# A change to a kernel

A Trainium2 kernel in raw Bass. Each change is traced through the code before it is run; then its result is given, and at the end why.

## The inputs

From the reference program:

~~~python
D_MODEL = 1024
BATCH = 1
SEQ = 2048
DEPTH = 1
DEC_BATCH = 8
DEC_SEQ = 8
PAST_LEN = 4096
PAGE_SIZE = 128
HEAD_DIM = 64
N_HEADS = D_MODEL // HEAD_DIM
SWA_HEADS = N_HEADS // 2
GDN_HEADS = N_HEADS - SWA_HEADS
SWA_KV_HEADS = 2
GQA_GROUP = SWA_HEADS // SWA_KV_HEADS
WINDOW = 128
ATTN_SCALE = HEAD_DIM ** -0.5
GDN_DK = HEAD_DIM
GDN_DV = HEAD_DIM
CONV_W = 4
GDN_CHUNK = 64
N_GROUPS = 8
EXPERTS_PER_GROUP = 8
N_EXPERTS = N_GROUPS * EXPERTS_PER_GROUP
TOP_K_IN_GROUP = 2
D_EXPERT = D_MODEL // 4
MOE_BLOCK = 128
EPS = 1e-6
SWA_Q = SWA_HEADS * HEAD_DIM
SWA_KV = SWA_KV_HEADS * HEAD_DIM
GDN_QK = GDN_HEADS * GDN_DK
GDN_V = GDN_HEADS * GDN_DV
GDN_CONV_CH = 2 * GDN_QK + GDN_V
D_MIX = SWA_Q + GDN_V
IN_SPLITS = (SWA_Q,
             SWA_Q + SWA_KV,
             SWA_Q + 2 * SWA_KV,
             SWA_Q + 2 * SWA_KV + GDN_CONV_CH,
             SWA_Q + 2 * SWA_KV + GDN_CONV_CH + GDN_V,
             SWA_Q + 2 * SWA_KV + GDN_CONV_CH + GDN_V + GDN_HEADS)
~~~

The reference program's inputs, by name, type and shape:

~~~text
x_prompt: float32 [1, 2048, 1024]
x_sample: float32 [8, 8, 1024]
cache_swa_k: float32 [1, 8, 128, 2, 64]
cache_swa_v: float32 [1, 8, 128, 2, 64]
state_gdn_conv: float32 [1, 8, 3, 1536]
state_gdn: float32 [1, 8, 8, 64, 64]
norm_mix: float32 [1, 1024]
w_in: float32 [1, 1024, 2832]
swa_sinks: float32 [1, 8]
gdn_conv_w: float32 [1, 4, 1536]
gdn_A_log: float32 [1, 8]
gdn_dt_bias: float32 [1, 8]
gdn_norm_w: float32 [1, 64]
w_out: float32 [1, 1024, 1024]
norm_ffn: float32 [1, 1024]
w_router_group: float32 [1, 1024, 8]
b_router_group: float32 [1, 8]
w_router_expert: float32 [1, 1024, 64]
b_router_expert: float32 [1, 8, 8]
w_exp_gate: float32 [1, 64, 1024, 256]
w_exp_up: float32 [1, 64, 1024, 256]
w_exp_down: float32 [1, 64, 256, 1024]
norm_final: float32 [1024]
~~~

## The kernel

This version passes the check below. Parts that the changes do not touch are left out, as marked.

~~~python
import math
from contextlib import ExitStack
import numpy as np
import concourse.bass as bass
from concourse import mybir
F32 = mybir.dt.float32
I32 = mybir.dt.int32
U32 = mybir.dt.uint32
ALU = mybir.AluOpType
ACT = mybir.ActivationFunctionType
AX = mybir.AxisListType.X
P = 128
D = 1024
SEQ = 2048
NT = SEQ // P
ABSENT = 1 << 20
DB, DT = 8, 8
# ... lines 18 to 20 left out
H = 8
HD = 64
KVH = 2
W = 128
# ... lines 25 to 32 left out
NR = NG + NE
# ... lines 34 to 38 left out
STEPS = [2, 4, 8, 16]
BL = 32
# ... lines 41 to 46 left out
def constants():
# ... lines 48 to 53 left out
    same = (i[:, None] // DT == i[None, :] // DT)
# ... lines 55 to 71 left out
    row = np.arange(P)
    seq = 2 * np.arange(DB // 2)[None, :] + row[:, None] // HD
    key, tok = np.arange(W + NS), row % DT
    at = key[None, None, :] - W
# ... lines 76 to 99 left out
ROUTE_MIX = ROUTE["live"].stop
ROUTE_ALL = ROUTE["place0"].stop
class Chain:
    def __init__(self, eng, sem):
        self.eng, self.sem, self.base, self.n = eng, sem, 0, 0
# ... lines 105 to 114 left out
    def sb(self, name, shape, dt=F32):
        return self.enter_context(self.nc.sbuf_tensor(self.prefix + name, shape, dt))
# ... lines 117 to 148 left out
    def __init__(self, sem, n=1, short=None):
        self.sem, self.n = sem, n
        self.short = n if short is None else short
    def after(self, eng, t, k=None):
        if t >= 0:
            here = self.short if t == SAMPLES else self.n
            lost = self.n - self.short if t > SAMPLES else 0
            eng.wait_ge(self.sem, self.n * t - lost + (here if k is None else min(k, here)))
def project_in(nc, A, S):
    WK, WC, WZ, WV = H * HD, H * HD + KVH * HD, H * HD + KVH * HD + CC, 2 * H * HD + KVH * HD + CC
    WAB = WV + KVH * HD
    ST, SN = 4, SEQ // 4
# ... lines 161 to 175 left out
    with Phase(nc, "p1_") as ctx:
        sb, sem = ctx.sb, ctx.sem
        on = Once(ctx)
        two = range(2)
        def count(name, n=1):
            return Count(sem(name), n)
        w = sb("w", [P, KC, DIN])
        gain, ident, half = sb("gain", [P, D]), sb("ident", [P, P]), sb("half", [P, 2 * H])
# ... lines 184 to 209 left out
        sums = sb("sums", [P, SN])
# ... lines 211 to 226 left out
        ps = ctx.psum([P, 8, 512])
# ... lines 228 to 260 left out
        def _(sp):
            def load_x(t):
                if t >= 4:
                    turned.after(sp, t - 4 if t < 6 else t - 2)
                sp.dma_start(x_at(t)[0:n_rows(t)], rows(xp, t) if t < NT else xs).then_inc(
# ... lines 266 to 268 left out
            sp.dma_start(half[:], A["c_half"]).then_inc(on["consts_in"], 16)
            sp.dma_start(gain[:], A["norm_mix"].to_broadcast([P, D])).then_inc(on["consts_in"], 16)
            sp.dma_start(ident[:], A["c_ident"]).then_inc(on["consts_in"], 16)
# ... lines 272 to 287 left out
            sp.dma_start(log_rate[:], A["gdn_A_log"].to_broadcast([P, H])).then_inc(on["gates_in"], 16)
            sp.dma_start(shift[:], A["gdn_dt_bias"].to_broadcast([P, H])).then_inc(on["gates_in"], 16)
# ... lines 290 to 300 left out
            def store_samples():
                sp.wait_ge(on["us_ready"], 5)
                for g in range(6):
                    r = slice(g % 2 * NS, g % 2 * NS + NS)
                    for lo, hi, name, to in PIECES:
                        a, b = max(lo, 512 * g), min(hi, 512 * (g + 1))
                        if a < b:
                            src = us[r, g // 2, a - 512 * g:b - 512 * g]
                            c = slice(to + a - lo, to + b - lo)
                            dst = conv_s[:, CW - 1:, c] if name == "conv" else rows(S[name], NT, NS)[:, c]
                            sp.dma_start(dst, src).then_inc(on["us_out"], 16)
                ab_at = WAB - 512 * 5
                sp.dma_start(ab[0:NS, NT, :], us[NS:P, 2, ab_at:ab_at + 2 * H]).then_inc(on["ab_in"], 16)
# ... lines 314 to 327 left out
            def root_chain(s, step):
                if step == 0:
                    sums_kept.after(sp, s)
                    for g in range(4):
                        sp.dma_start(S["sums"][s, g], sums[32 * g:32 * g + 4]).then_inc(on["sums_out"], 16)
# ... lines 333 to 415 left out
            for b in two:
                sp.wait_ge(win_out[b], 16 * sum(3 if m == 4 else 1 for s in range(ST) for m in range(5)
                                                if win_users(s, m) % 2 == b))
                sp.wait_ge(z_out[b], 16 * NT // 2)
                sp.wait_ge(v_out[b], 16 * NT // 2)
# ... lines 421 to 423 left out
        def _(pool):
# ... lines 425 to 428 left out
            def root(t):
# ... lines 430 to 435 left out
                nc.gpsimd.tensor_tensor(rstd[b][0:r], ms[b][0:r], half[0:r, 0:1], ALU.pow).then_inc(rooted.sem, 1)
            for t in range(4):
                root(t)
            def sample_roots():
# ... lines 440 to 442 left out
                nc.gpsimd.tensor_tensor(s_root, s_root, half[0:NS], ALU.pow).then_inc(on["s_root_own"], 1)
# ... lines 444 to 460 left out
        def _(act):
# ... lines 462 to 488 left out
            def tanh(q, c):
                summed_taps.after(act, q)
                silu_done.after(act, q - 2)
                nc.scalar.activation(th[q % 2][:], y[:, c, :], ACT.Tanh, scale=0.5).then_inc(tanh_done.sem, 1)
# ... lines 493 to 502 left out
            def back(s, k):
# ... lines 504 to 527 left out
            def sample_tanh():
                act.wait_ge(on["s_summed"], 1)
                nc.scalar.activation(s_tmp, s_y, ACT.Tanh, scale=0.5).then_inc(on["s_tanh"], 1)
# ... lines 531 to 544 left out
            for s in range(ST):
                for n in range(NJ + 1):
# ... lines 547 to 584 left out
                    if n == KEEP_AT:
                        sums_done.after(act, 2 * s + 1)
                        act.wait_ge(on["sums_out"], 64 * s)
                        nc.scalar.copy(sums[:], ps[:, 6, :]).then_inc(sums_kept.sem, 1)
# ... lines 589 to 593 left out
            nc.scalar.activation(log_rate[:], log_rate[:], ACT.Exp).then_inc(on["rate_ready"], 1)
            act.wait_ge(on["abs_ready"], 1)
            nc.scalar.activation(eg, eg, ACT.Exp, scale=-1.0).then_inc(on["exps_ready"], 1)
            act.wait_ge(on["exps_ready"], 1)
            nc.scalar.activation(eg, eg, ACT.Ln, bias=1.0).then_inc(on["log_ready"], 1)
            act.wait_ge(on["soft_ready"], 1)
            nc.scalar.activation(gb[:, :, H:2 * H], eg[:, :, H:], ACT.Exp, scale=-1.0).then_inc(on["gb_ready"], 1)
        @block.vector
        def _(dve):
# ... lines 603 to 612 left out
            def convolve(s, i, c, job):
                q = 12 * s + i
                src = ext[q % 3]
# ... lines 616 to 638 left out
            def scale(s, u):
# ... lines 640 to 643 left out
            def back(s, k):
# ... lines 645 to 666 left out
            def sample_conv():
# ... lines 668 to 670 left out
                part = s_tmp.rearrange("p c (b t) -> p c b t", b=DB)
                nc.vector.tensor_tensor(out, s_ext[:, :, :, 0:DT], taps[0], ALU.mult).then_inc(on["s_taps"], 1)
                for k in range(1, CW):
                    nc.vector.tensor_tensor(part, s_ext[:, :, :, k:k + DT], taps[k], ALU.mult).then_inc(on["s_taps"], 1)
# ... lines 675 to 684 left out
            def sample_wide():
                dve.wait_ge(on["s_rooted"], 1)
                for u in (1, 0):
                    nc.vector.tensor_copy(s_wide[u], bc(s_root[:, u * H:(u + 1) * H], [NS, H, HD], 2)).then_inc(on["s_widened"], 1)
# ... lines 689 to 755 left out
        def _(pe):
# ... lines 757 to 791 left out
            def back(s, k):
# ... lines 793 to 869 left out
            tr(ps[:, 6, 0:CW * CC // P], taps_in, ident[0:CW * CC // P, 0:CW * CC // P]).then_inc(on["taps_turned"], 1)
# ... lines 871 to 916 left out
class Signal:
    def __init__(self, sem, n, ahead=1):
        self.sem, self.n, self.ahead = sem, n, ahead
    def back(self, i, d):
# ... lines 921 to 923 left out
    def part(self, i, k):
# ... lines 925 to 927 left out
def bc(ap, shape, axis):
    return ap.unsqueeze(axis).to_broadcast(shape)
# ... lines 930 to 940 left out
        self.sums, self.tops = sums[:, 0:n], cut(tops, 0, (n, NG + 1))
# ... lines 942 to 947 left out
        self.both = cut(both, 0, (n + 1, NE))
        self.bias, self.route = bias, route
    def const(self, name):
        return self.route[:, ROUTE[name]]
class Pick:
# ... lines 953 to 955 left out
        own, red, tt, c = self.own, self.red, self.eng.tensor_tensor, self.c
# ... lines 957 to 962 left out
    def shift(self, lg, shifted):
        tt, c = self.eng.tensor_tensor, self.c
        lg9 = lg.rearrange("p n (g e) -> p n g e", e=EPG)
        self.red(c.tops, lg9, ALU.max)
        tt(c.ex, lg9, bc(c.tops, [P, c.n, NG + 1, EPG], 3), ALU.subtract).then_inc(shifted, 1)
    def pick_group(self):
        own, red, tt, c = self.own, self.red, self.eng.tensor_tensor, self.c
# ... lines 970 to 977 left out
        own, red, tt, c = self.own, self.red, self.eng.tensor_tensor, self.c
# ... lines 979 to 989 left out
        own, tt, c = self.own, self.eng.tensor_tensor, self.c
# ... lines 991 to 994 left out
        own, tt, c = self.own, self.eng.tensor_tensor, self.c
# ... lines 996 to 1002 left out
        own, red, tt, c = self.own, self.red, self.eng.tensor_tensor, self.c
# ... lines 1004 to 1013 left out
    both = c.both.rearrange("p t e -> p (t e)")
    mm(out[:, 0:(n + 1) * NE], upto[:], both, start=True, stop=False)
    for d in range(1, n + 1):
        ins = mm(out[:, d * NE:(n + 1) * NE], ones[:], both[:, 0:(n + 1 - d) * NE], start=False, stop=(d == n))
    return ins
def mix_prompt(nc, A, S, O, K):
    GH, KV = H * HD, KVH * HD
    NL = len(STEPS)
    NQ, SI = NT + 1, SAMPLES
    with Phase(nc, "p3_") as ctx:
        sb, sem = ctx.sb, ctx.sem
        on = Once(ctx)
        two = range(2)
        def count(name, n=1, short=None):
            return Count(sem(name), n, short)
# ... lines 1029 to 1033 left out
        ident = K["ident"]
        upto, after, ones = (sb(n, [P, P]) for n in ("upto", "after", "ones"))
        blocks = sb("blocks", [P, NL + 2, BL])
        band, band0 = sb("band", [P, 2 * W]), sb("band0", [P, 2 * W])
# ... lines 1038 to 1043 stand in the diff
        aq = [sb(f"aq{b}", [P, 4, P]) for b in two]
        ak = [sb(f"ak{b}", [P, 2, 2 * W]) for b in two]
        av = [sb(f"av{b}", [P, 2, KVH * HD]) for b in two]
        zs = [sb(f"zs{b}", [P, H, HD]) for b in two]
        th = sb("th", [P, H, HD])
        x = sb("x", [P, D])
        gt, dec = sb("gt", [P, H, P]), sb("dec", [P, H, P])
        lt = [sb(f"lt{b}", [P, H, P]) for b in two]
        qkt = [sb(f"qkt{b}", [P, H, P]) for b in two]
        inv, turned, yc = (sb(n, [P, H, BL]) for n in ("inv", "turned", "yc"))
# ... lines 1054 to 1069 left out
        s_upto, s_after, own_seq = (sb(n, [P, k]) for n, k in (("s_upto", P), ("s_after", P), ("own_seq", DB)))
# ... lines 1071 to 1080 left out
        e_all = oo[:].rearrange("p h d -> p (h d)")[:, 0:NT * H].rearrange("p (t h) -> p t h", t=NT)
# ... lines 1082 to 1084 left out
        bias, route = keys_flat[:, 6 * NE:6 * NE + NR], keys_flat[:, 6 * NE + NR:6 * NE + NR + ROUTE_MIX]
        choices = [Choice(hi - lo, vc_flat[:, 0:360], vc_flat[:, 360:365], vc_flat[:, 365:410], vc_flat[:, 410:425],
                          vc_flat[:, 425:585], vc_flat[:, 585:745], kct_flat[:, 0:640], kct_flat[:, 640:1024], bias, route)
# ... lines 1088 to 1093 left out
        def lg_of(t):
            return lg[:, t % 10, :]
        s_prod = oo[:].rearrange("p h d -> p (h d)").rearrange("p (c m t) -> p c m t", c=2, m=4)
        ps = ctx.psum([P, 8, 512], "ps")
# ... lines 1098 to 1104 stand in the diff
        p_ready, pn_ready = count("p_ready"), count("pn_ready", 2)
        pt_act, pt_vec, state_own = count("pt_act", 2, 1), count("pt_vec", 2, 1), count("state_own", 1, 0)
        mixt_act, hsq_ready, hnt_act, lg_ready = (count(n) for n in ("mixt_act", "hsq_ready", "hnt_act", "lg_ready"))
        r_ready, r2_ready, qs_read, o_ready, state_ready, oss_ready, mix_ready = (count(n) for n in (
            "r_ready", "r2_ready", "qs_read", "o_ready", "state_ready", "oss_ready", "mix_ready"))
        lt_ready, qk_read, qkt_ready, zs_ready = (count(n) for n in ("lt_ready", "qk_read", "qkt_ready", "zs_ready"))
        yc_ready, inv_ready, turned_ready = count("yc_ready", NL, 2), count("inv_ready", NL + 1, 3), count(
# ... lines 1112 to 1118 stand in the diff
            "proj_done", 2)
# ... lines 1120 to 1127 stand in the diff
                 (gain_o[HD:P], A["gdn_norm_w"].rearrange("o (d u) -> (o d) u", u=1))]
        WEIGHTS = [(w_out[v * HD:(v + 1) * HD, 2 * a:2 * a + 2],
                    w_window[v * GH // 2:(v + 1) * GH // 2].rearrange("(j a d) n -> a d j n", a=2, d=HD)[a])
                   for v in two for a in two]
        WEIGHTS += [(w_out[:, 4:8], w_delta.rearrange("(c p) n -> p c n", p=P)),
                    (gain, A["norm_ffn"].to_broadcast([P, D])),
                    (w_route[:, :, 0:NG], A["w_router_group"][0].rearrange("(c p) n -> p c n", p=P)),
                    (w_route[:, :, NG:], A["w_router_expert"][0].rearrange("(c p) n -> p c n", p=P))]
        FIRST_IN, SECOND_IN, THIRD_IN, WEIGHTS_IN = (16 * len(x) for x in (FIRST, SECOND, THIRD, WEIGHTS))
        SMALL_S = [(s_upto, A["c_s_upto"]), (s_after, A["c_s_after"]), (own_seq, A["c_s_own"]),
# ... lines 1138 to 1142 left out
        SAMPLES_IN = 16 * len(SMALL_S)
        COPIES = []
        for name, cache, at in (("k", A["cache_swa_k"], GH), ("v", A["cache_swa_v"], GH + KV)):
# ... lines 1146 to 1153 left out
        def data(t):
            return NT if t == SI else t if t < SI else t - 1
# ... lines 1156 to 1159 left out
        def block_of(b):
            return slice(b * BL, b * BL + BL)
        def half_of(k):
            return slice((k % 2) * HD, (k % 2) * HD + HD)
# ... lines 1164 to 1167 left out
        def _(sp):
            def load(dst, src, sem):
                sp.dma_start(dst if isinstance(dst, bass.AP) else dst[:], src).then_inc(sem, 16)
# ... lines 1171 to 1199 left out
            def load_x(t):
# ... lines 1201 to 1203 left out
                else:
                    load(x, rows(A["x_prompt"][0], data(t)), x_in.sem)
# ... lines 1206 to 1219 left out
            for dst, src in COPIES:
                sp.dma_start(dst, src).then_inc(on["copied"], 16)
# ... lines 1222 to 1249 left out
        def _(pool):
            nc.gpsimd.memset(state[:], 0.0).then_inc(on["cleared"], 1)
            for b in two:
# ... lines 1253 to 1263 stand in the diff
                pool.wait_ge(on["e_ready"], 2)
                kdv_done.after(pool, t - 2)
                if t == SI:
                    pool.wait_ge(on["s_exps"], 1)
                left = es[:, H:] if t == SI else e_left[:, data(t), :]
                nc.gpsimd.tensor_tensor(kd[b][:], kv[b][:, 0], bc(left, [P, H, HD], 2), ALU.mult
                                        ).then_inc(kd_ready.sem, 1)
            def own_gates():
                pool.wait_ge(on["samples_in"], SAMPLES_IN)
                nc.gpsimd.tensor_tensor(g_own[:], bc(gates[0:NS, NT, 0:H], [NS, DB, H], 1), bc(own_seq[0:NS], [NS, DB, H], 2),
                                        ALU.mult).then_inc(on["g_own_ready"], 1)
            def sample_states():
                pool.wait_ge(on["s_products"], 1)
                pool.wait_ge(on["s_exps"], 1)
                nc.gpsimd.tensor_tensor(s_state[:], s_state[:], bc(s_gt[:], [P, H // 2, DB, HD], 3), ALU.mult
# ... lines 1279 to 1288 left out
            def output_roots(t):
# ... lines 1290 to 1292 left out
                nc.gpsimd.tensor_tensor(r8[:], ms8[:], half[:, 0:H], ALU.pow).then_inc(r8_ready.sem, 1)
            def layer_root(t):
# ... lines 1295 to 1297 left out
                nc.gpsimd.tensor_tensor(hr[:], hms[:], half[:, 0:1], ALU.pow).then_inc(hr_ready.sem, 1)
# ... lines 1299 to 1301 left out
            def red(out, src, op):
                size, tt = src.shape[-1], nc.gpsimd.tensor_tensor
                while size > 2:
# ... lines 1305 to 1312 left out
                    src = half_at
# ... lines 1314 to 1336 left out
            def send_rows(g, first, last):
# ... lines 1338 to 1340 left out
                for n in range(first, last):
                    t, k = n // 2, n % 2
                    r, at = n_rows(lo + t), ROUTE["rowid"].start + 2 * (lo + t) + k
                    pool.wait_ge(K["ids_out"], 16 * (2 * lo + n))
# ... lines 1345 to 1359 stand in the diff
                if t in SEND_AT:
                    send_rows(*SEND_AT[t])
                if t == SI:
# ... lines 1363 to 1368 left out
            layer_root(NQ - 1)
        @block.scalar
        def _(act):
# ... lines 1372 to 1384 stand in the diff
                    return
                yc_done.after(act, t)
                x_done.after(act, t, NL)
                nc.scalar.copy(yc[:].rearrange("p h e -> p (h e)"), ps[:, 0, 0:H * BL]).then_inc(far_ready.sem, 1)
            def spread_inverse(t):
# ... lines 1390 to 1392 left out
                for q in two:
                    even, odd = block_of(2 * q), block_of(2 * q + 1)
                    nc.scalar.copy(invt[b][even, :, 0:BL], turned[even])
                    nc.scalar.copy(invt[b][odd, :, BL:], turned[odd])
                x_done.after(act, t)
                for q in two:
                    even = block_of(2 * q)
# ... lines 1400 to 1404 left out
            def probabilities(t):
                nmax_ready.after(act, t)
                if t == SI:
                    for n in range(4):
                        nc.scalar.activation(s_s[:, n, :], s_s[:, n, :], ACT.Exp, bias=nm8[:, n:n + 1], accum_out=sum8[:, n:n + 1])
                    nc.scalar.activation(sm8[:, 0:4], sm8[:, 0:4], ACT.Exp).then_inc(p_ready.sem, 1)
# ... lines 1411 to 1414 left out
                nc.scalar.activation(sm8[:], sm8[:], ACT.Exp).then_inc(p_ready.sem, 1)
# ... lines 1416 to 1438 left out
            def gate_tanh(t):
# ... lines 1440 to 1442 left out
                nc.scalar.activation(th[:], zs[b][:], ACT.Tanh, scale=0.5).then_inc(th_ready.sem, 1)
# ... lines 1444 to 1461 left out
            def layer_square(t):
                h_ready.after(act, t)
                r = n_rows(t)
                act.dma_start(rows(S["h"], data(t), r), h[0:r]).then_inc(h_out.sem, 16)
# ... lines 1466 to 1469 left out
            def turned_hn(t):
                hn_ready.after(act, t)
                r = n_rows(t)
                act.dma_start(rows(S["hn"], data(t), r), hn[0:r].rearrange("p c q -> p (c q)")).then_inc(hn_out.sem, 16)
# ... lines 1474 to 1495 left out
            def exponents(g):
                act.wait_ge(on["shifted"], g + 1)
                nc.scalar.activation(choices[g].ex, choices[g].ex, ACT.Exp).then_inc(on["exps"], 1)
# ... lines 1499 to 1505 left out
            for dst, src in FIRST:
                act.dma_start(dst[:], src).then_inc(on["first_in"], 16)
            for dst, src in SECOND:
# ... lines 1509 to 1527 stand in the diff
                if t == SI:
                    sample_products()
                if back:
# ... lines 1531 to 1541 left out
                if back:
# ... lines 1543 to 1560 left out
        def _(dve):
# ... lines 1562 to 1565 left out
            def lower(t):
# ... lines 1567 to 1573 left out
                ins.then_inc(lt_ready.sem, 1)
            def query_keys(t):
                b = t % 2
                o_done.after(dve, t - 2)
                tt(odd_even(qkt[b][:]), kkqk[:, :, :, 1, :], odd_even(dec[:]), ALU.mult).then_inc(qk_read.sem, 1)
            def causal(t):
                b = t % 2
                qk_read.after(dve, t)
                if t == SI:
                    dve.wait_ge(on["samples_in"], SAMPLES_IN)
                tt(qkt[b][:], qkt[b][:], bc((s_upto if t == SI else upto)[:], [P, H, P], 1), ALU.mult).then_inc(qkt_ready.sem, 1)
# ... lines 1585 to 1590 left out
            def first_inverse(t):
# ... lines 1592 to 1595 left out
                tt(inv[:], small(0), bc(blocks[:, 0, :], [P, H, BL], 1), ALU.mult).then_inc(on["pair_own"], 1)
                dve.wait_ge(on["pair_own"], t + 1)
                tt(inv[:], inv[:], bc(blocks[:, NL + 1, :], [P, H, BL], 1), ALU.add).then_inc(inv_ready.sem, 1)
                turn(t, 1)
            def level_products(t, n):
# ... lines 1601 to 1603 left out
                tt(yc[:], small(0), bc(blocks[:, n + 1, :], [P, H, BL], 1), ALU.mult).then_inc(yc_ready.sem, 1)
# ... lines 1605 to 1610 left out
            def sample_terms():
                b = SI % 2
                scale = bc(es[0:NS, 0:H], [NS, H, HD], 2)
# ... lines 1614 to 1616 left out
                tt(r[0:NS], ps[0:NS, 4, :].rearrange("p (h d) -> p h d", h=H), scale, ALU.mult).then_inc(on["r_own"], 1)
                mix_ready.after(dve, SI - 1)
                tt(o[0:NS], ps[0:NS, 5, :].rearrange("p (h d) -> p h d", h=H), scale, ALU.mult).then_inc(qs_read.sem, 1)
# ... lines 1620 to 1631 left out
            def state_terms(t):
# ... lines 1633 to 1636 left out
                scale = bc(e_up[:, data(t), :].rearrange("p (m a) -> p a m", a=2), [P, 2, 4, HD], 3)
                qs_done.after(dve, t)
                v_done.after(dve, t - 1)
                tt(odd_even(r[:]), ksqs[:, :, 0], scale, ALU.mult).then_inc(on["r_own"], 1)
                mix_ready.after(dve, t - 1)
                tt(odd_even(o[:]), ksqs[:, :, 1], scale, ALU.mult).then_inc(qs_read.sem, 1)
# ... lines 1643 to 1645 left out
                tt(state[:], state[:], bc(gtot[:, data(t), :], [P, H // 2, HD], 2), ALU.mult).then_inc(state_own.sem, 1)
# ... lines 1647 to 1668 left out
            def output_norm(t):
                b = t % 2
                r8_ready.after(dve, t)
                tt(o[:], o[:], bc(r8[:], [P, H, HD], 2), ALU.mult).then_inc(on["norm_own"], 1)
# ... lines 1673 to 1676 left out
            def mask(t, g):
# ... lines 1678 to 1682 left out
                if t == SI:
                    if g == 0:
                        dve.wait_ge(on["samples_in"], SAMPLES_IN)
# ... lines 1686 to 1688 left out
                stt(s[:, 4 * g:4 * g + 4, :], banks.rearrange("p a (j k) -> p (a j) k", j=2), ATT,
                    bc((band if t else band0)[:], [P, 4, 2 * W], 1), ALU.mult, ALU.add).then_inc(masked.sem, 1)
# ... lines 1691 to 1729 left out
            def window_output(t):
                pv_done.after(dve, t)
                proj_done.after(dve, t - 1)
                if t == SI:
# ... lines 1734 to 1737 left out
                    ins.then_inc(swa_mixed.sem, 1)
                    return
                nc.vector.tensor_copy(mixt[:, 0:4, :], ps[:, 7, :].rearrange("p (m t) -> p m t", m=4)
                                      ).then_inc(swa_mixed.sem, 1)
            def layer_sum(t, n):
# ... lines 1743 to 1747 left out
                tt(h[:, cols], ps[:, 7 - n, :], x[:, cols], ALU.add).then_inc(h_ready.sem, 1)
# ... lines 1749 to 1775 left out
            def count_experts(g):
                lo, hi = GROUPS[g]
                c = choices[g]
                picks[g].pick_second()
                if lo <= SI < hi:
                    own(nc.vector.tensor_scalar(c.both[:, SI - lo, :], c.both[:, SI - lo, :], c.const("live"), None, ALU.mult))
# ... lines 1782 to 1789 stand in the diff
            query_keys(0)
            dve.wait_ge(on["second_in"], SECOND_IN)
            first_inverse(0)
            causal(0)
            for n in range(NL):
# ... lines 1795 to 1802 left out
            for t in range(NQ):
                front, back = t + 1 < NQ, t > 0
# ... lines 1805 to 1863 left out
                if back and front:
# ... lines 1865 to 1876 left out
            layer_norm(NQ - 1)
            turned_hn(NQ - 1)
        @block.tensor
# ... lines 1880 to 1893 stand in the diff
                             kq[b][half_of(k), k // 2].rearrange("p c t -> p (c t)"), start=True, stop=True)
                ins.then_inc(kkqk_done.sem, 1)
            def diagonal_blocks(t):
                qk_read.after(pe, t)
                lt_ready.after(pe, t)
                for k in range(H):
                    for b in range(4):
                        ins = mm(ps[block_of(b), 0, k * BL:(k + 1) * BL], lt[t % 2][block_of(b), k, block_of(b)],
                                 blocks[block_of(b), NL + 1, :], start=True, stop=True)
# ... lines 1903 to 1941 left out
            def state_products(t):
# ... lines 1943 to 1948 left out
                if t == SI:
                    pe.wait_ge(on["samples_in"], SAMPLES_IN)
# ... lines 1951 to 1962 left out
                ins.then_inc(qs_done.sem, 1)
            def turn_products():
# ... lines 1965 to 1968 left out
                ins.then_inc(qs_done.sem, 1)
# ... lines 1970 to 1980 left out
            def new_values(t, part):
# ... lines 1982 to 1999 left out
                ins.then_inc((v1_done, lv_done, v_done)[part].sem, 1)
            def state_and_output(t):
                b = t % 2
                kd_ready.after(pe, t)
                vn_ready.after(pe, t)
                for k in range(0 if t == SI else H):
                    ins = mm(ps[half_of(k), 5, (k // 2) * HD:(k // 2 + 1) * HD], kd[b][:, k, :], vn[:, k, :],
# ... lines 2007 to 2011 left out
                qkt_ready.after(pe, t)
                for k in range(H):
                    ins = mm(ps[:, 4, k * HD:(k + 1) * HD], qkt[b][:, k, :], vn[:, k, :], start=True, stop=True)
                ins.then_inc(o_done.sem, 1)
            def scores(t, g):
                b = t % 2
# ... lines 2018 to 2024 stand in the diff
                if t == SI:
                    flat = aq[b][:].rearrange("p m t -> p (m t)")
                    for d in range(4 * g, 4 * g + 4):
                        for v in two:
                            row, at = 64 * (d % 2) + 32 * v, d // 2 % 2 * (W + NS)
                            mm(ps[row:row + 32, 6 + g, at:at + W], flat[half_of(v), 32 * d:32 * d + 32], kct[half_of(v), d, :],
                               start=True, stop=True)
                            ins = mm(ps[row:row + 32, 6 + g, at + W:at + W + NS], flat[half_of(v), 32 * d:32 * d + 32],
                                     ak[b][half_of(v), 0, 0:NS], start=True, stop=True)
                    ins.then_inc(scored.sem, 1)
                    return
                for j in two:
                    for a in two:
                        ins = mm(ps[:, (4 if g else 6) + a, j * 256:(j + 1) * 256], aq[b][half_of(a), 2 * g + j, :],
                                 ak[b][half_of(a), 0 if g == a else 1, :], start=True, stop=True)
                ins.then_inc(scored.sem, 1)
# ... lines 2041 to 2097 left out
            def project(t, n, part):
# ... lines 2099 to 2104 left out
                for c in range(4 * part, 4 * part + 4):
                    ins = mm(ps[:, 7 - n, :], mixt[:, c, :], w_out[:, c, n * 512:(n + 1) * 512],
                             start=(c == 0), stop=(c == KC - 1))
                if part:
                    ins.then_inc(proj_done.sem, 1)
            def turn_hn(t):
                hn_ready.after(pe, t)
                for a in two:
                    for c in range(4):
                        ins = tr(ps[:, 4 + a, c * P:(c + 1) * P], hn[:, 4 * a + c, :], ident[:])
                    ins.then_inc(hnt_turned.sem, 1)
            def logits(t):
# ... lines 2117 to 2124 stand in the diff
                    pe.wait_ge(on["g_own_ready"], 1)
                    mm(ps[:, 7, P:P + H], s_upto[:], gates[:, NT, 0:H], start=True, stop=True)
                    mm(ps[:, 7, P + H:P + 2 * H], s_after[:], gates[:, NT, 0:H], start=True, stop=False)
                    mm(ps[:, 7, P + H:P + 2 * H], ident[:], gates[:, NT, 2 * H:], start=False, stop=True)
                    ins = mm(ps[:, 7, 2 * P:2 * P + DB * H], ones[0:NS, :], g_own[:].rearrange("p b h -> p (b h)"),
                             start=True, stop=True)
                if t in COUNT_AT:
                    pe.wait_ge(on["both_ready"], COUNT_AT[t] + 1)
                    ins = earlier(mm, ps[:, 7, P:], choices[COUNT_AT[t]], upto, ones)
# ... lines 2134 to 2154 stand in the diff
                front, back = t + 1 < NQ, t > 0
                state_products(t)
                scores(t, 0)
# ... lines 2158 to 2162 left out
                if back:
# ... lines 2164 to 2167 left out
                if back:
                    project(t - 1, 0, 0)
                new_values(t, 0)
                if back:
                    project(t - 1, 0, 1)
                if front:
                    diagonal_blocks(t + 1)
                new_values(t, 1)
# ... lines 2176 to 2181 stand in the diff
                    level_update(t + 1, 0)
                state_and_output(t)
                if front:
# ... lines 2185 to 2195 left out
                if back:
# ... lines 2197 to 2200 left out
                    sample_kdv(2)
                window_output(t)
                if front:
# ... lines 2204 to 2214 stand in the diff
                    turn_hn(t - 1)
                if front:
                    far_products(t + 1)
                if back and front:
# ... lines 2219 to 2221 left out
            h_ready.after(pe, NQ - 2)
            lg_ready.after(pe, NQ - 3)
            turn_mix(NQ - 1)
            for part in two:
                project(NQ - 1, 0, part)
            turn_hn(NQ - 2)
            for part in two:
                project(NQ - 1, 1, part)
# ... lines 2230 to 2241 left out
def moe(nc, A, S, O, K):
# ... lines 2243 to 2250 left out
    with Phase(nc, "p5_") as ctx:
        sb, sem = ctx.sb, ctx.sem
        on = Once(ctx)
# ... lines 2254 to 2259 left out
        two = range(2)
# ... lines 2261 to 2288 left out
        ident, w = K["ident"], K["w"]
        work = h_all[:].rearrange("p t d -> p (t d)")
        upto, ones, route = work[:, 6 * D:6 * D + P], work[:, 6 * D + P:6 * D + 2 * P], work[:, 7 * D:7 * D + ROUTE_ALL]
        bias = work[:, 8 * D:8 * D + NR]
# ... lines 2293 to 2320 left out
        half = sb("half", [P, 2 * H])
        ss, ms, rs = ([sb(f"{n}{c}", [P, 1]) for c in kept] for n in ("ss", "ms", "rs"))
        ps = ctx.psum([P, 8, 512])
# ... lines 2324 to 2343 left out
        def _(sp):
            for sig in signals:
                sp.sem_inc(sig.sem, sig.n * sig.ahead)
            sp.dma_start(bias[:, 0:NG], A["b_router_group"].to_broadcast([P, NG])).then_inc(on["bias_in"], 16)
# ... lines 2348 to 2351 left out
            sp.dma_start(upto, A["c_upto"]).then_inc(on["sums_in"], 16)
            sp.dma_start(ones, A["c_ones"]).then_inc(on["sums_in"], 16)
            sp.dma_start(lists, S["ids"][0:NE * PLACES].rearrange("(e b) c -> e b c", e=NE)[:, 0, :]).then_inc(on["lists_in"], 16)
            sp.dma_start(half[:], A["c_half"]).then_inc(on["tail_in"], 16)
            def load_weights(j, e, b):
                sp.wait_ge(gu_done.sem, gu_done.back(j, R))
                for t, (src, arrived) in enumerate(((wg, gate_in), (wu, up_in))):
                    sp.dma_start(w_gu[b][:, t].rearrange("p c f -> p (c f)"),
                                 src[bass.ds(e, 1)].rearrange("o (p c) f -> p (o c f)", p=P)).then_inc(arrived[b], 16)
                sp.wait_ge(down_done.sem, down_done.back(j, R))
# ... lines 2362 to 2379 left out
            with sp.Fori(NE - R, total, R) as i:
                for b in ring:
                    e = sp.value_load(owner[0:1, bass.ds(2 * (i + (b + R - NE)), 1)], min_val=0, max_val=NE - 1)
                    q = sp.value_load(owner[0:1, bass.ds(2 * (i + (b + 2 * R - NE)) + 1, 1)], min_val=0, max_val=NE * PLACES)
                    sp.wait_ge(homes_own.sem, homes_own.back(i + (b + R - NE), R))
# ... lines 2385 to 2391 left out
            sp.dma_start(h_all[:, early:NT, :], S["h"][early * P:SEQ].rearrange("(n p) d -> p n d", p=P)).then_inc(on["h_in"], 16)
            sp.dma_start(h_all[0:NS, NT, :], S["h"][SEQ:NTOK]).then_inc(on["h_in"], 16)
# ... lines 2394 to 2402 left out
            sp.dma_start(gain, A["norm_final"].unsqueeze(0).to_broadcast([P, D])).then_inc(on["tail_in"], 16)
            for t in range(2, CB):
                fetch(t)
            def store(t):
                sp.wait_ge(on["out_ready"], t + 1)
                sp.dma_start(rows(yp, t) if t < NT else ys, out[t % OB][0:n_rows(t)]).then_inc(stored[t % OB], 16)
# ... lines 2409 to 2416 left out
        def _(pool):
            def gather(j, b):
                pool.wait_ge(xt_ready.sem, xt_ready.back(j, R))
# ... lines 2420 to 2430 left out
            def gather_listed(j, b, arrived):
                ts, tt = nc.gpsimd.tensor_scalar, nc.gpsimd.tensor_tensor
                pool.wait_ge(xt_ready.sem, xt_ready.back(j, R))
                pool.wait_ge(raw_in[b], arrived)
                apart(pool, on["slots_ready"], 1)
                def step(k):
                    pool.wait_ge(step_own.sem, step_own.part(j + (-NE), k))
# ... lines 2438 to 2444 left out
                tt(none_f[:], none_f[:], spare[:, 1:2].to_broadcast([P, 4]), ALU.mult).then_inc(step_own.sem, 1)
# ... lines 2446 to 2449 left out
                tt(none_f[:], none_f[:], spare[:, 2:3].to_broadcast([P, 4]), ALU.add).then_inc(step_own.sem, 1)
# ... lines 2451 to 2509 left out
            def root(t):
# ... lines 2511 to 2514 left out
                nc.gpsimd.tensor_tensor(rs[c][0:r], ms[c][0:r], half[0:r, 0:1], ALU.pow).then_inc(on["rs_ready"], 1)
# ... lines 2516 to 2519 left out
        def _(act):
            act.wait_ge(on["shifted"], 1)
            nc.scalar.activation(last.ex, last.ex, ACT.Exp).then_inc(on["exps"], 1)
            def gate(j, b):
                act.wait_ge(gu_done.sem, gu_done.all(j))
                act.wait_ge(mid_ready.sem, mid_ready.back(j, 2))
                nc.scalar.activation(th[b], ps[:, 2 + b, 0:DE], ACT.Tanh, scale=0.5).then_inc(th_ready.sem, 1)
# ... lines 2527 to 2530 left out
            def blocks(i, first=0):
# ... lines 2532 to 2551 left out
            def weights(t):
# ... lines 2553 to 2555 left out
                for k in range(2):
                    nc.scalar.activation(diag[t % 2][k], ident[:], ACT.Copy, scale=w[:, n, k:k + 1]).then_inc(on["diag_ready"], 1)
# ... lines 2558 to 2571 left out
        def _(dve):
# ... lines 2573 to 2641 left out
            def turn_x(j, b, bx, x_count):
                dve.wait_ge(x_in[bx], x_count)
                dve.wait_ge(gu_done.sem, gu_done.back(j, 2))
                nc.vector.transpose(xt[b].rearrange("p c (g r) -> p g c r", g=4), x[bx].rearrange("p (g a c) -> p g c a", g=4, c=KC)
                                    ).then_inc(xt_ready.sem, 1)
            def gate(j, b):
                dve.wait_ge(th_ready.sem, th_ready.all(j))
                dve.wait_ge(midt_ready.sem, midt_ready.back(j, 2))
# ... lines 2650 to 2654 left out
            def evacuate_y(j, b, sent):
                dve.wait_ge(down_done.sem, down_done.part(j, 1))
                dve.wait_ge(y_out[b], sent)
                nc.vector.tensor_copy(y[b][:, 0:512], ps[:, 0 if b else 5, :]).then_inc(y_vec.sem, 1)
            def turn_mid(j, b):
                dve.wait_ge(mid_ready.sem, mid_ready.all(j))
                dve.wait_ge(down_done.sem, down_done.back(j, 2))
# ... lines 2662 to 2666 left out
            def blocks(i, first=0):
# ... lines 2668 to 2693 left out
            def scale(t):
# ... lines 2695 to 2707 left out
        def _(pe):
# ... lines 2709 to 2712 left out
            earlier(mm, ps[:, 3, :], last, upto, ones).then_inc(on["counted"], 1)
# ... lines 2714 to 2725 left out
            def gate_up(j, b, bw, arrived):
                pe.wait_ge(xt_ready.sem, xt_ready.all(j))
                pe.wait_ge(mid_ready.sem, mid_ready.back(j, 2))
# ... lines 2729 to 2733 left out
            def down(j, b, bw, arrived):
                pe.wait_ge(midt_ready.sem, midt_ready.all(j))
                pe.wait_ge(down_in[bw], arrived)
                for n in two:
                    pe.wait_ge(y_act.sem if n else y_vec.sem, y_vec.back(j, 2))
# ... lines 2739 to 2742 left out
            def blocks(i, first=0):
# ... lines 2744 to 2792 left out
def build(nc, A, O):
    S = scratch(nc)
    project_in(nc, A, S)
    with Phase(nc, "k_") as keep:
        K = {"ident": keep.sb("ident", [P, P])}
# ... lines 2798 to 2816 left out
    arrays, A, O = {}, {}, {}
# ... lines 2818 to 2823 left out
        A[name] = nc.dram_tensor(f"in_{name}", a.shape, mybir.dt.from_np(a.dtype), kind="ExternalInput").ap()
# ... lines 2825 to 2829 left out
~~~

## The check

Each version is built for the chip and then run in the instruction-level simulator with its race detector on. The run must end, and the outputs must be finite and agree with the reference within bounds. A version can fail by a data race, a semaphore race, a deadlock, NaN or inf, wrong values, a read of memory that it has not written, or a refusal by the build. The simulator fills memory that was never written with NaN and refuses most reads of bytes that still belong to an earlier tile.

## Change 1, to the kernel above

~~~diff
--- before.py
+++ after.py
@@ -1038,6 +1038,7 @@
         half = sb("half", [P, 2 * H])
         gates = sb("gates", [P, TILES, 3 * H])
         e_up, e_left = sb("e_up", [P, NT, H]), sb("e_left", [P, NT, H])
+        g_cols, g_rows, g_sum = sb("g_cols", [P, 4, NT, 2]), sb("g_rows", [P, P]), sb("g_sum", [P, NT, H])
         gtot = sb("gtot", [P, NT, H // 2])
         kq = [sb(f"kq{b}", [P, H // 2, 2, P]) for b in two]
         kv = [sb(f"kv{b}", [P, 2, H, HD]) for b in two]
@@ -1098,7 +1099,7 @@
         kq_in, kv_in, aq_in, ak_in, av_in, z_in = ([sem(f"{n}{b}_in") for b in two] for n in (
             "kq", "kv", "aq", "ak", "av", "z"))
         x_in = count("x_in", 16)
-        gt_ready, kd_ready, r8_ready, hr_ready = (count(n) for n in ("gt_ready", "kd_ready", "r8_ready", "hr_ready"))
+        kd_ready, r8_ready, hr_ready = (count(n) for n in ("kd_ready", "r8_ready", "hr_ready"))
         dec_ready, th_ready, vn1_ready, vn_ready, osq_ready = (count(n) for n in (
             "dec_ready", "th_ready", "vn1_ready", "vn_ready", "osq_ready"))
         far_ready, invt_ready = count("far_ready", 1, 0), count("invt_ready")
@@ -1112,7 +1113,8 @@
             "turned_ready", NL + 1, 3)
         masked, nmax_ready, den_ready, swa_mixed = count("masked", 2), count("nmax_ready"), count("den_ready"), count("swa_mixed")
         h_ready, hn_ready, hnt_vec = count("h_ready", 2), count("hn_ready"), count("hnt_vec")
-        scored, dsum_done, kkqk_done, qs_done = count("scored", 2), count("dsum_done", 2), count("kkqk_done"), count("qs_done")
+        scored, dsum_done, kkqk_done, qs_done = count("scored", 2), count("dsum_done"), count("kkqk_done"), count("qs_done")
+        limited = count("limited", 1, 0)
         yc_done, x_done = count("yc_done", NL + 2, 3), count("x_done", NL + 1, 2)
         v1_done, lv_done, v_done, kdv_done, o_done = (count(n) for n in ("v1_done", "lv_done", "v_done", "kdv_done", "o_done"))
         pt_turned, pv_done, mixt_turned, proj_done = count("pt_turned", 4, 2), count("pv_done"), count("mixt_turned"), count(
@@ -1120,8 +1122,8 @@
         hnt_turned, lg_done = count("hnt_turned", 2), count("lg_done")
         h_out, hn_out = count("h_out", 16), count("hn_out", 16)
         w_window, w_delta = A["w_out"][0][0:GH], A["w_out"][0][GH:]
-        FIRST = [(upto, A["c_upto"]), (after, A["c_after"]), (ones, A["c_ones"])]
-        SECOND = [(ident, A["c_ident"]), (half, A["c_half"]), (blocks, A["c_blocks"].rearrange("p (l e) -> p l e", l=NL + 2))]
+        FIRST = [(upto, A["c_upto"]), (after, A["c_after"]), (ones, A["c_ones"]), (ident, A["c_ident"])]
+        SECOND = [(half, A["c_half"]), (blocks, A["c_blocks"].rearrange("p (l e) -> p l e", l=NL + 2))]
         THIRD = [(band0, A["c_band0"]), (band, A["c_band"]),
                  (sinks_in, A["swa_sinks"].to_broadcast([P, H])),
                  (gain_o[0:HD], A["gdn_norm_w"].rearrange("o (d u) -> (o d) u", u=1)),
@@ -1253,11 +1255,10 @@
                 nc.gpsimd.memset(invt[b][:], 0.0).then_inc(on["invt_cleared"], 1)
             pool.wait_ge(on["first_in"], FIRST_IN)
             pool.wait_ge(on["gates_in"], 16)
-            def spread_gates(t):
-                dsum_done.after(pool, t - 1)
-                mask = s_upto if t == SI else upto
-                nc.gpsimd.tensor_tensor(gt[:], bc(gates[:, data(t), 0:H], [P, H, P], 2), bc(mask[:], [P, H, P], 1), ALU.mult
-                                        ).then_inc(gt_ready.sem, 1)
+            def spread_gates():
+                pool.wait_ge(on["samples_in"], SAMPLES_IN)
+                nc.gpsimd.tensor_tensor(gt[:], bc(gates[:, NT, 0:H], [P, H, P], 2), bc(s_upto[:], [P, H, P], 1), ALU.mult
+                                        ).then_inc(on["gt_ready"], 1)
             def key_decay(t):
                 b = t % 2
                 pool.wait_ge(kv_in[b], use(t))
@@ -1345,15 +1346,14 @@
                     pool.indirect_dma_start(out=S["ids"].rearrange("r (c u) -> (r c) u", u=1),
                                             out_offset=bass.IndirectOffsetOnAxis(ap=place_i[0:r, t, k:k + 1], axis=0),
                                             in_=route[0:r, at:at + 1], in_offset=None).then_inc(K["ids_out"], 16)
-            spread_gates(0)
-            spread_gates(1)
+            nc.gpsimd.tensor_copy(g_cols[:].rearrange("p g t a -> p t g a"),
+                                  gates[:, 0:NT, 0:H].rearrange("p t (g a) -> p t g a", a=2)).then_inc(on["g_cols_ready"], 1)
             key_decay(0)
             pool.wait_ge(on["second_in"], SECOND_IN)
             for t in range(NQ):
                 if t == 1:
                     own_gates()
-                if t + 2 < NQ:
-                    spread_gates(t + 2)
+                    spread_gates()
                 if t in PLACE_AT:
                     weigh_rows(PLACE_AT[t])
                     place_rows(PLACE_AT[t])
@@ -1372,13 +1372,18 @@
             def four(bank):
                 return ps[:, bank, :].rearrange("p (h t) -> p h t", h=4)
             def pair_decays(t):
-                qkt_ready.after(act, t - 1)
+                dsum_done.after(act, t)
+                qk_read.after(act, t - 1)
                 lt_ready.after(act, t - 1)
-                for n in two:
-                    dsum_done.after(act, t, n + 1)
-                    for k in range(4):
-                        ins = nc.scalar.activation(dec[:, 4 * n + k, :], ps[:, 6 + n, k * P:(k + 1) * P], ACT.Exp,
-                                                   bias=gates[:, data(t), 2 * H + 4 * n + k:2 * H + 4 * n + k + 1])
+                src, bias, scale = ps[:, 2:4, :].rearrange("p a (h t) -> p (a h) t", h=4), gates[:, data(t), 2 * H:], 1.0
+                if t != SI:
+                    for k in range(H):
+                        ins = nc.scalar.activation(dec[:, k, :], src[:, k, :], ACT.Relu, bias=g_sum[:, data(t), k:k + 1], scale=-1.0)
+                    ins.then_inc(limited.sem, 1)
+                    limited.after(act, t)
+                    src, scale = dec, -1.0
+                for k in range(H):
+                    ins = nc.scalar.activation(dec[:, k, :], src[:, k, :], ACT.Exp, bias=bias[:, k:k + 1], scale=scale)
                 ins.then_inc(dec_ready.sem, 1)
             def far_copy(t):
                 if t == SI:
@@ -1509,19 +1514,19 @@
                 act.dma_start(dst[:], src).then_inc(on["second_in"], 16)
             act.wait_ge(on["gates_done"], 1)
             flat = "p t h -> p (t h)"
-            sums = ps[:, 0, 0:3 * NT * H].rearrange("p (n c) -> p n c", n=3)
-            nc.scalar.activation(e_up[:].rearrange(flat), sums[:, 0], ACT.Exp).then_inc(on["e_ready"], 1)
+            nc.scalar.activation(e_up[:].rearrange(flat), ps[:, 0, 0:NT * H], ACT.Exp).then_inc(on["e_ready"], 1)
             act.wait_ge(on["left_ready"], 1)
             nc.scalar.activation(e_left[:], e_left[:], ACT.Exp).then_inc(on["e_ready"], 1)
-            nc.scalar.activation(e_all[:].rearrange(flat), sums[:, 2], ACT.Exp).then_inc(on["e_all_ready"], 1)
+            nc.scalar.activation(e_all[:].rearrange(flat), ps[:, 5, 0:NT * H], ACT.Exp).then_inc(on["e_all_ready"], 1)
             act.wait_ge(on["e_all_ready"], 1)
             e_tot = e_all[:].rearrange("p t (m a) -> p a t m", a=2)
             nc.scalar.copy(gtot[0:HD], e_tot[0:HD, 0])
             nc.scalar.copy(gtot[HD:P], e_tot[HD:P, 1]).then_inc(on["e_ready"], 1)
+            act.wait_ge(on["g_sum_ready"], 1)
             pair_decays(0)
+            pair_decays(1)
             act.wait_ge(on["invt_cleared"], 2)
             far_copy(0)
-            pair_decays(1)
             spread_inverse(0)
             for t in range(NQ):
                 front, back = t + 1 < NQ, t > 0
@@ -1782,8 +1787,12 @@
                 nc.vector.memset(c.both[:, c.n, :], 0.0).then_inc(on["both_ready"], 1)
             dve.wait_ge(on["gates_in"], 16)
             dve.wait_ge(on["gates_done"], 1)
-            tt(e_left[:], ps[:, 1, NT * H:2 * NT * H].rearrange("p (t h) -> p t h", t=NT), gates[:, 0:NT, 2 * H:], ALU.add
+            tt(e_left[:], ps[:, 1, 0:NT * H].rearrange("p (t h) -> p t h", t=NT), gates[:, 0:NT, 2 * H:], ALU.add
                ).then_inc(on["left_ready"], 1)
+            dve.wait_ge(on["g_rows_done"], 1)
+            nc.vector.tensor_copy(g_rows[:], ps[:, 4, 0:P]).then_inc(on["g_rows_ready"], 1)
+            sums = ps[:, 6, 0:NT * H].rearrange("p (t h) -> p t h", t=NT)
+            nc.vector.tensor_copy(g_sum[:], sums).then_inc(on["g_sum_ready"], 1)
             dve.wait_ge(on["e_ready"], 3)
             dve.wait_ge(on["cleared"], 1)
             lower(0)
@@ -1880,14 +1889,27 @@
         def _(pe):
             mm, tr = nc.tensor.matmul, nc.tensor.transpose
             def pair_sums(t):
-                gt_ready.after(pe, t)
-                for n in two:
-                    mm(ps[:, 6 + n, :], (s_after if t == SI else after)[:], gt[:, 4 * n:4 * n + 4, :].rearrange("p h t -> p (h t)"),
-                       start=True, stop=True).then_inc(dsum_done.sem, 1)
+                qk_read.after(pe, t - 1)
+                lt_ready.after(pe, t - 1)
+                if t == SI:
+                    pe.wait_ge(on["gt_ready"], 1)
+                    for n in two:
+                        ins = mm(ps[:, 2 + n, :], s_after[:], gt[:, 4 * n:4 * n + 4, :].rearrange("p h t -> p (h t)"),
+                                 start=True, stop=True)
+                    ins.then_inc(dsum_done.sem, 1)
+                    return
+                for a in two:
+                    for g in range(4):
+                        part, k = block_of(g), 2 * g + a
+                        row = g * BL + 2 * data(t) + a
+                        ins = mm(ps[:, 2 + k // 4, k % 4 * P:(k % 4 + 1) * P],
+                                 ident[part, row:row + 1].to_broadcast([BL, P]), g_rows[part, :], start=True, stop=True)
+                ins.then_inc(dsum_done.sem, 1)
             def key_products(t):
                 b = t % 2
                 pe.wait_ge(kq_in[b], use(t))
                 invt_ready.after(pe, t - 1)
+                dec_ready.after(pe, t)
                 for k in range(H):
                     at = (k % 2 * 4 + k // 2) * 256
                     ins = mm(ps[:, at // 512, at % 512:at % 512 + 256], kq[b][half_of(k), k // 2, 0, :],
@@ -2018,7 +2040,6 @@
                 if g == 0:
                     pe.wait_ge(aq_in[b], use(t))
                     pe.wait_ge(ak_in[b], use(t))
-                    dec_ready.after(pe, min(t + 1, NQ - 1))
                     lg_ready.after(pe, t - 2)
                 elif t != SI:
                     qs_read.after(pe, t)
@@ -2117,8 +2138,6 @@
                 hnt_vec.after(pe, t)
                 hnt_act.after(pe, t)
                 swa_mixed.after(pe, min(t + 1, NQ - 1))
-                if t + 3 < NQ:
-                    dec_ready.after(pe, t + 3)
                 for c in range(KC):
                     ins = mm(ps[:, 7, 0:NR], hnt[:, c, :], w_route[:, c, :], start=(c == 0), stop=(c == KC - 1))
                 if t == SI - 3:
@@ -2134,21 +2153,24 @@
                 ins.then_inc(lg_done.sem, 1)
             pe.wait_ge(on["first_in"], FIRST_IN)
             pe.wait_ge(on["gates_in"], 16)
-            for n, m in enumerate((upto, after, ones)):
-                ins = mm(ps[:, n % 2, n * NT * H:(n + 1) * NT * H].rearrange("p (t h) -> p t h", t=NT), m[:],
-                         gates[:, 0:NT, 0:H], start=True, stop=True)
+            for bank, m in ((0, upto), (1, after), (5, ones), (6, upto)):
+                ins = mm(ps[:, bank, 0:NT * H].rearrange("p (t h) -> p t h", t=NT), m[:], gates[:, 0:NT, 0:H],
+                         start=True, stop=True)
             ins.then_inc(on["gates_done"], 1)
+            pe.wait_ge(on["g_cols_ready"], 1)
+            mm(ps[:, 4, 0:P], g_cols[:].rearrange("p g t a -> p (g t a)"), upto[:], start=True, stop=True
+               ).then_inc(on["g_rows_done"], 1)
+            pe.wait_ge(on["g_rows_ready"], 1)
+            pair_sums(0)
             pe.wait_ge(on["e_ready"], 3)
-            pair_sums(0)
             key_products(0)
             pe.wait_ge(on["second_in"], SECOND_IN)
             diagonal_blocks(0)
+            pair_sums(1)
             for n in range(NL):
                 level_products(0, n)
                 level_update(0, n)
             far_products(0)
-            dec_ready.after(pe, 0)
-            pair_sums(1)
             far_update(0)
             pe.wait_ge(on["cleared"], 1)
             for t in range(NQ):
@@ -2176,6 +2198,8 @@
                 if front:
                     level_products(t + 1, 0)
                 new_values(t, 2)
+                if t + 2 < NQ:
+                    pair_sums(t + 2)
                 if back:
                     project(t - 1, 1, 0)
                 if front:
@@ -2204,11 +2228,6 @@
                     level_products(t + 1, 3)
                 if t == SI:
                     sample_kdv(3)
-                if t + 2 < NQ:
-                    if back:
-                        h_ready.after(pe, t - 1)
-                    swa_mixed.after(pe, t)
-                    pair_sums(t + 2)
                 if front:
                     level_update(t + 1, 3)
                 if back and front:
~~~

### Trace

1. Hunks in order.
   - Adds SBUF `g_cols`, `g_rows`, `g_sum`, 512 bytes per partition each.
   - Drops `gt_ready`; `dsum_done` goes from 2 to 1 per tile; adds `limited` (1, short 0).
   - Moves `ident` from SECOND to FIRST.
   - Pool: `spread_gates` runs once, for the sample tile, at t == 1; adds the `g_cols` copy.
   - ACT: `pair_decays` reads banks 2-3 and gains a Relu pass. The prologue reads `ones` sums from bank 5 and runs `pair_decays(1)` before `far_copy(0)`.
   - DVE: `e_left` reads bank 1 at column 0; copies bank 4 to `g_rows` and bank 6 to `g_sum`.
   - PE: `pair_sums` writes banks 2-3; `key_products` waits `dec_ready`; `scores` and `logits` lose `dec_ready` waits. The prologue is rewritten. `pair_sums(t + 2)` moves to after `new_values(t, 2)`, and the closing `h_ready`/`swa_mixed` waits go.

2. Is the algebra equal? The old value was `after`.T times g·`upto`, the sum of g over i < j <= t, and 0 for t < i. The new `g_cols` column is 32g + 2·tile + a, holding head 2g + a. `mm(g_cols, upto)` gives `g_rows[row, t]` = G_t. `ident[part, row:row+1]` broadcast to [32, 128] selects that row and spreads G_t over all 128 partitions. Tile 3, g = 2, a = 1: row 64 + 6 + 1 = 71, inside 64..95, head 5, bank 3, columns 128..255. ACT reads `(a h)` index 5 there. Relu(-G_t + G_i) is G_i - G_t for t >= i when the log gates are at most 0, else 0; then Exp(-that + bias). This matches the old value, and the exponent stays bounded. Highest row: tile 15, a = 1, g = 3: 96 + 31 = 127, in bounds.

3. Are the operands legal? The weights start at partition 0, 32, 64 or 96, the same as the moving operand, with K = 32 and 128 fp32 columns within a bank. Pool copies SBUF to SBUF with three free dimensions. ACT takes [P,1] biases from SBUF. Relu is a filler in every table set per the Trainium skill's ScalarE page. `dec` as `src` is sliced the same way as an AP. Space grows by 1.5 KiB; the total cannot be formed.

4. Prologue data: who writes before each reader? PE waits `first_in` (now 64, with ident), which covers ident before `pair_sums(0)`. The four gate sums go to banks 0, 1, 5, 6, with the increment on the last; matmuls complete in order. Pool fills `g_cols`, PE waits `g_cols_ready` and writes bank 4, DVE waits `g_rows_done` and copies, PE waits `g_rows_ready`. ACT waits `g_sum_ready` before its first Relu. Every new tensor is written first.

5. Prologue bank reuse. Bank 0 and 5 readers (ACT) finish before the third `e_ready`, which PE awaits before `key_products(0)`. Bank 1: DVE's read gives `left_ready`, which ACT waits for, then `e_ready`. Bank 6: `g_sum_ready` goes to ACT, then `dec_ready`, then PE at `key_products(0)`. Bank 4 is covered by `g_rows_ready`. DVE on 1, 4, 6 and ACT on 0, 5 never meet in a bank.

6. Prologue cycles? ACT `pair_decays(0)` needs `dsum_done` 1, given by `pair_sums(0)`, whose t - 1 waits are skipped. `key_products(0)` then needs `dec_ready` 1. DVE runs `lower(0)` and `query_keys(0)`. PE `diagonal_blocks(0)` and `pair_sums(1)` need those two. ACT `pair_decays(1)` needs `dsum_done` 2. `far_copy(0)` comes after it and is needed only by the later far step. The chain ends.

7. Is `dec` overwritten early? Its readers are `query_keys`, incrementing `qk_read`, and `lower`, ending in `lt_ready`. `causal` does not read `dec`. ACT waits both for t - 1, so replacing `qkt_ready` is sound. The in-place Exp waits `limited`: t = 0 waits 1; after the sample tile the lost count is 1, so the target equals the increments made. At the sample tile there is no Relu and no wait.

8. Steady state in banks 2-3. `pair_sums(t + 2)` waits `qk_read` and `lt_ready` of t + 1, the DVE readers of `kkqk`. `key_products(t + 2)` waits `dec_ready(t + 2)`, the ACT reader. Could ACT produce it too late? The old `scores(t + 1, 0)` already waited on `dec_ready(t + 2)`, and the dependency itself exists there. Whether the probability transposes or `new_values` use banks 2-3 in between lies in left-out lines.

9. The removed waits: does anything else lean on them? For t >= 1, `turn_hn(t - 1)` waits `hn_ready`, past `h_ready`, and `scores(t + 1, 0)` waits `lg_ready(t - 1)`, whose `logits(t - 1)` waited `swa_mixed(t)`. For t = 0 neither exists: `scores(1, 0)` writes bank 7, which DVE `window_output(0)` reads. The remaining cover is a wait on later DVE work: PE runs `level_update(1, 3)` and `far_products(1)` after its PV matmuls, and these need DVE results. If DVE follows the same order as PE, `window_output(0)` precedes them. That DVE loop is left out, so this stays open.

10. Sample tile: Pool fills `gt` once, after `samples_in`, which `own_gates` awaits at the same trip. PE waits `gt_ready` 1. The heads land as 4n + k in banks 2-3, as ACT reads them. `gt` is written only once, so no overwrite.

11. Row tiles: for a = 0, g = 0 (rows 0-31) and g = 1 (rows 32-63) both write bank 2, all quadrants, back to back. The Trainium skill's PSUM page says different row tiles may not access one bank at once, and that this collides on silicon. The older code separates them: `key_products` puts odd heads in banks 2-3, and `scores` uses bank + a. This is a real hazard on the chip. Whether the race detector models concurrent row tiles of one in-order PE queue is not shown; the values would be right in queue order.

12. Weighing: algebra, counts, prologue ordering and bank handover close. Open are the row-tile sharing of banks 2 and 3, the t = 0 `swa_mixed` cover, and unseen users of banks 2-3. None is a certain failure. The riskiest access is `pair_sums` writing banks 2-3, closed on its printed neighbours by `qk_read.after(pe, t - 1)`, `lt_ready.after(pe, t - 1)` and `dec_ready.after(pe, t)`. The forecast is a pass, with a bank conflict or race as the main alternative.

Verdict before the run: it passes the check (chance of passing: 62 in 100).

### Result

The version failed with a data race.

~~~text
PsumBankConflict: PSUM bank conflict (core 0): PE WRITE(p3_ps) and the earlier PE WRITE(p3_ps) both use PSUM bank 2, partitions 0-31, and nothing orders them: the earlier instruction is PE instruction #1208 and engine PE is only synchronized with PE instructions through #1207. PSUM collision: two Tensor Engine matmuls from different row tiles (stationary operands at SBUF partitions 0 and 32, tiling mode 32x128) write the same PSUM bank quadrant (partitions 0-127 and 0-127) without ordering. The PE array runs different row tiles of one tiling mode concurrently; on trn2 this is NRT error 1004 (PSUM_COLLISION) at 4 or more fp32 columns per matmul and silently wrong sums at 1-2 columns.
Prior Instruction I-8369 :  PE Matmult wait:S[p3_g_rows_ready]>=1 out=[dt.float32@p3_ps_set+1024:[[4096, 128], [1, 128]]] in=[dt.float32@p3_g_rows_set:[[128, 32], [1, 128]], dt.float32@k_ident_set:[[128, 32], [0, 128]]] start_tensor_calc=True stop_tensor_calc=True tile_size=(32, 128) tile_position=(0, 0) 
Current Instruction I-8370 :  PE Matmult out=[dt.float32@p3_ps_set+1280:[[4096, 128], [1, 128]]] in=[dt.float32@p3_g_rows_set+4096:[[128, 32], [1, 128]], dt.float32@k_ident_set+4128:[[128, 32], [0, 128]]] start_tensor_calc=True stop_tensor_calc=True tile_size=(32, 128) tile_position=(32, 0) 
~~~

## Trying a fix

Step 11 found this fault. I-8369 and I-8370 are the a = 0, g = 0 and g = 1 products of `pair_sums(0)`: stationary partitions 0 and 32, both in bank 2. The g = 2 and g = 3 products repeat it in bank 3. One row tile per bank is needed.

~~~diff
--- before.py
+++ after.py
@@ -1901,8 +1901,8 @@
                 for a in two:
                     for g in range(4):
-                        part, k = block_of(g), 2 * g + a
+                        k = 2 * g + a
                         row = g * BL + 2 * data(t) + a
                         ins = mm(ps[:, 2 + k // 4, k % 4 * P:(k % 4 + 1) * P],
-                                 ident[part, row:row + 1].to_broadcast([BL, P]), g_rows[part, :], start=True, stop=True)
+                                 ident[:, row:row + 1].to_broadcast([P, P]), g_rows[:], start=True, stop=True)
                 ins.then_inc(dsum_done.sem, 1)
             def key_products(t):
~~~

Column `row` of the identity is one-hot over all 128 partitions, so the full product still spreads row `row` of `g_rows`; its other finite rows are multiplied by zero. Every product now uses the single 128-row tile, so none conflicts within banks 2 and 3. No count, wait or space total changes. Hidden users of those banks and the removed `swa_mixed` wait at t = 0 may still show a second fault, which keeps the chance moderate. Chance of passing: 68 in 100.

The patched version passed the check.

The pass confirms that the reported pair was the fault, and the patch cures it: all products of a prompt tile share one 128-row tile, though this version was not run on a chip. "One row tile per bank is needed" is too strong, since the message faults only writes to one bank quadrant "without ordering". The patch gives up the 32-row split, and with it any overlap of row tiles. The rest of the change stands.

## Why change 1 failed

The deciding rule is in the message and on the Trainium skill's PSUM page: two row tiles of one tiling mode must not write the same bank × quadrant at once. Disjoint columns and queue order on PE do not help. Before the change, `pair_sums` used all 128 rows of `after` and `gt`, so it had one row tile. The fault is real on a chip: both sources give error 1004 at this width.

The trace in hindsight. Step 11 had the pair, a bank and the rule, then left it open because it was "not shown" that the race detector models row tiles. Step 12 turned that into "None is a certain failure". The three waits that it named for banks 2-3 guard against the DVE and ACT readers; they order none of the products of one `pair_sums` call among themselves. Yet no wait separates the matmuls, and the pair occurs at `pair_sums(0)` on every schedule, so by the page's rule alone it was a certain fault met early.

Step 11 even noted the printed sign: `key_products` and the prompt branch of `scores` give each half its own bank. The sample branch of `scores` gives each half its own output quadrants. "The values would be right in queue order" holds only where the products run one after another. The chip runs these row tiles concurrently, and the page reports wrong sums or an error for such writes. Step 3 looked at start partition, K and the column count within a bank, without pairing row tiles with banks.

The open points of steps 8 and 9, other users of banks 2-3 and the `swa_mixed` cover at t = 0, concern lines that the patched version keeps, and it passed. That does not prove them safe on a chip.

To carry over. When a change splits matmuls over partition blocks of the array, list each one's start row, output bank and output quadrants; two different row tiles of one tiling mode that write one bank and quadrant with nothing but queue order between them are a fault, even at disjoint columns.
